# A change to a kernel

A Trainium2 kernel in Tile. Each change is traced through the code before it is run; then its result is given, and at the end why.

## The inputs

From the reference program:

~~~python
D_MODEL = 1024
BATCH = 1
SEQ = 512
DEPTH = 2
N_META = 16
N_A = DEPTH // 2
N_B = DEPTH - N_A
N_HEADS = 8
HEAD_DIM = D_MODEL // N_HEADS
D_FF = 2816
CONV_WIDTH = 3
BLOCK = 128
PAD = (-N_META) % BLOCK
LN_EPS = 1e-5
DEEPNORM_ALPHA = (2 * DEPTH) ** 0.25
DEEPNORM_BETA = (8 * DEPTH) ** -0.25
NEG_INF = -1e30
kernel_name = "yoco_shortconv_fox_macaron_deepnorm"
_drawn_inputs = setup_inputs
def setup_inputs(seed: int = 0) -> dict:
    key = jax.random.key(seed)
    ks = jax.random.split(key, 20)
    f32 = jnp.float32
    def nrm(k, shape, scale):
        return jax.random.normal(k, shape, f32) * scale
    d_s = D_MODEL ** -0.5
    f_s = D_FF ** -0.5
    x = nrm(ks[0], (BATCH, SEQ, D_MODEL), 1.0)
    meta = nrm(ks[1], (N_META, D_MODEL), 1.0)
    ffn1_wg = nrm(ks[2], (DEPTH, D_MODEL, D_FF), d_s)
    ffn1_wu = nrm(ks[3], (DEPTH, D_MODEL, D_FF), d_s)
    ffn1_wd = nrm(ks[4], (DEPTH, D_FF, D_MODEL), f_s * DEEPNORM_BETA)
    ffn2_wg = nrm(ks[5], (DEPTH, D_MODEL, D_FF), d_s)
    ffn2_wu = nrm(ks[6], (DEPTH, D_MODEL, D_FF), d_s)
    ffn2_wd = nrm(ks[7], (DEPTH, D_FF, D_MODEL), f_s * DEEPNORM_BETA)
    ln_gain = 1.0 + nrm(ks[8], (DEPTH, 3, D_MODEL), 0.02)
    ln_bias = nrm(ks[9], (DEPTH, 3, D_MODEL), 0.02)
    conv_w_in = nrm(ks[10], (N_A, D_MODEL, 3 * D_MODEL), d_s)
    conv_w = nrm(ks[11], (N_A, CONV_WIDTH, D_MODEL), CONV_WIDTH ** -0.5)
    conv_w_out = nrm(ks[12], (N_A, D_MODEL, D_MODEL), d_s * DEEPNORM_BETA)
    w_k = nrm(ks[13], (D_MODEL, D_MODEL), d_s)
    w_v = nrm(ks[14], (D_MODEL, D_MODEL), d_s * DEEPNORM_BETA)
    w_f = nrm(ks[15], (D_MODEL, N_HEADS), d_s * 0.5)
    kv_w = jnp.concatenate([w_k, w_v, w_f], axis=1)
    f_bias = 3.0 + nrm(ks[16], (N_HEADS,), 0.5)
    attn_w_q = nrm(ks[17], (N_B, D_MODEL, D_MODEL), d_s)
    attn_w_o = nrm(ks[18], (N_B, D_MODEL, D_MODEL), d_s * DEEPNORM_BETA)
    return {"x": x, "meta": meta,
            "ffn1_wg": ffn1_wg, "ffn1_wu": ffn1_wu, "ffn1_wd": ffn1_wd,
            "ffn2_wg": ffn2_wg, "ffn2_wu": ffn2_wu, "ffn2_wd": ffn2_wd,
            "ln_gain": ln_gain, "ln_bias": ln_bias,
            "conv_w_in": conv_w_in, "conv_w": conv_w, "conv_w_out": conv_w_out,
            "kv_w": kv_w, "f_bias": f_bias,
            "attn_w_q": attn_w_q, "attn_w_o": attn_w_o}
def setup_inputs(seed=0):
    import zlib
    import numpy as np
    out = dict(_drawn_inputs(seed))
    spreads = {}
    factors = {'meta': 10.935, 'f_bias': 26.624, 'attn_w_q': 2.986}
    for name, (base, spread) in spreads.items():
        noise = np.random.default_rng([zlib.crc32(name.encode()), seed]).standard_normal(out[name].shape)
        drawn = base * np.exp(spread * noise) if base else spread * noise
        out[name] = __import__('jax').numpy.asarray(drawn.astype(out[name].dtype))
    for name, factor in factors.items():
        out[name] = (out[name] * factor).astype(out[name].dtype)
    return out
~~~

## The kernel

This version passes the check below. Parts that the changes do not touch are left out, as marked.

~~~python
import math
from contextlib import ExitStack
import concourse.bass as bass
import concourse.tile as tile
from concourse import mybir
from concourse.masks import make_identity
from concourse._compat import with_exitstack
F32 = mybir.dt.float32
F32R = mybir.dt.float32r
I32 = mybir.dt.int32
AF = mybir.ActivationFunctionType
ALU = mybir.AluOpType
AX = mybir.AxisListType
PSUM = bass.MemoryType.PSUM
DRAM = bass.MemoryType.DRAM
P = 128
D = 1024
KD = D // P
S = 512
M = 16
T = S + M
FF = 2816
NF = FF // P
H = 8
DEPTH = 2
ALPHA = (2 * DEPTH) ** 0.25
EPS = 1e-5
NEG = -1e30
QSCALE = 1.0 / math.sqrt(P)
CHUNKS = ((0, 4), (4, 6), (10, 6), (16, 6))
LEAD = 3
LAG = (5, 7)
SOON = 600
AHEAD = 3
SPAN = (((0, 264), (264, 264)), ((16, 256), (272, 256), (16, 512)))
HW = 264
KH = KD // 2
@with_exitstack
def trunk_kernel(
    ctx: ExitStack,
    tc: tile.TileContext,
    x, meta,
    ffn1_wg, ffn1_wu, ffn1_wd, ffn2_wg, ffn2_wu, ffn2_wd,
    ln_gain, ln_bias, conv_w_in, conv_w, conv_w_out, kv_w, f_bias,
    attn_w_q, attn_w_o, out,
):
    nc = tc.nc
    cpool = ctx.enter_context(tc.tile_pool(name="cpool", bufs=1))
    act = ctx.enter_context(tc.tile_pool(name="act", bufs=1))
    xp = ctx.enter_context(tc.tile_pool(name="xp", bufs=14))
    hid = ctx.enter_context(tc.tile_pool(name="hid", bufs=12))
    rawp = ctx.enter_context(tc.tile_pool(name="rawp", bufs=3))
    wp = ctx.enter_context(tc.tile_pool(name="wp", bufs=5))
    gup = ctx.enter_context(tc.tile_pool(name="gup", bufs=8))
    nrm = ctx.enter_context(tc.tile_pool(name="nrm", bufs=1))
    tiny = ctx.enter_context(tc.tile_pool(name="tiny", bufs=2))
    dram = ctx.enter_context(tc.tile_pool(name="dram", bufs=1, space=DRAM))
    psp = ctx.enter_context(tc.tile_pool(name="psp", bufs=8, space=PSUM))
    def psum(name):
        return psp.tile([P, 512], F32, tag="ps", name=name)
    def htile(name, dtype=F32R):
        return hid.tile([P, T], dtype, tag="h", name=name)
    def gtile(name, n=T, dtype=F32):
        return gup.tile([P, T + 2], dtype, tag="g", name=name)[:, :n]
    def xtile(name, dtype=F32R):
        return xp.tile([P, KH, HW], dtype, tag="x", name=name)
    ident = cpool.tile([P, P], F32, name="ident")
    make_identity(nc, ident)
    ones_pre = cpool.tile([P, P], F32R, name="ones_pre")
    nc.gpsimd.memset(ones_pre.bitcast(F32), 1.0 / P)
    ones_all = cpool.tile([P, P], F32, name="ones_all")
    nc.gpsimd.memset(ones_all, 1.0 / D)
    tri = cpool.tile([P, P], F32, name="tri")
# ... lines 74 to 78 left out
    vecs = cpool.tile([P, 120], F32, name="vecs")
    fbias = cpool.tile([H, 1], F32, name="fbias")
    cqT = cpool.tile([P, 4, H], F32, name="cqT")
    y = act.tile([P, KD, T], F32, name="y")
    k_dram = dram.tile([H, P, T], F32, name="k_dram")
    v_dram = dram.tile([H, P, 5 * P], F32, name="v_dram")
    c_dram = dram.tile([H, T], F32, name="c_dram")
    def cols(t, h, layer):
        o, w = SPAN[layer][h]
        return t[:, :, o:o + w]
    def split_w(src, shape, home=None):
        n = math.prod(shape)
        if home:
            wh, wl = (home(t).rearrange("p k c -> p (k c)")[:, :KD * P] for t in ("wh", "wl"))
        else:
            wh = wp.tile([P, KD * P], F32R, tag="wh", name="wh")
            wl = wp.tile([P, KD * P], F32R, tag="wl", name="wl")
        if len(shape) == 3:
            a, b = (t[:, :n].rearrange("p (j k n) -> p j k n", j=shape[0], k=shape[1]) for t in (wh, wl))
        else:
            a, b = (t[:, :n].rearrange("p (k n) -> p k n", k=shape[0]) for t in (wh, wl))
        nc.scalar.copy(a, src)
        nc.vector.tensor_tensor(b, src, a.bitcast(F32), ALU.subtract)
        return a, b
    class Weights:
        def __init__(self, w_ap, r0, kn, c0, n):
            self.a, self.r0, self.kn, self.c0, self.n = w_ap, r0, kn, c0, n
            self.raw, self.got, self.home = {}, {}, {}
        def load(self, m):
            g = m // 2
            if g not in self.raw:
                raw = rawp.tile([P, KD, 256], F32, tag="raw", name="raw")
                self.raw[g] = raw
                c = self.c0 + g * 256
                nc.sync.dma_start(
                    raw[:, :self.kn, :],
                    self.a[self.r0:self.r0 + self.kn * P, c:c + 256].rearrange("(k p) n -> p k n", p=P))
            return self.raw[g]
        def __call__(self, m):
            if m not in self.got:
                raw = self.load(m)
                g = m - m % 2
                if self.kn <= KH:
                    src = raw[:, :self.kn, :].rearrange("p k (j n) -> p j k n", j=2)
                    wh, wl = split_w(src, (2, self.kn, P))
                    for j in range(2):
                        self.got[g + j] = wh[:, j], wl[:, j]
                else:
                    self.got[m] = split_w(
                        raw[:, :self.kn, (m - g) * P:(m - g + 1) * P], (self.kn, P), self.home.get(m))
            return self.got[m]
    class Quads:
        def __init__(self, aps):
            self.aps, self.raws, self.got, self.home = aps, {}, {}, {}
        def load(self, half):
            if half not in self.raws:
                raw = rawp.tile([P, KD, 256], F32, tag="raw", name="raw")
                raw = raw.rearrange("p (j k) n -> p j k n", j=2)
                self.raws[half] = raw
                for j, a in enumerate(self.aps):
                    nc.sync.dma_start(
                        raw[:, j], a[half * KH * P:(half + 1) * KH * P, :].rearrange(
                            "(k p) n -> p k n", p=P))
            return self.raws[half]
        def part(self, m, half):
            return self.load(half)[:, :, :, m * P:(m + 1) * P]
        def sums(self):
            if "s" in self.got:
                return
            s = wp.tile([P, KD * P], F32, tag="ws", bufs=1, name="s")
            s = s.rearrange("p (j k n) -> p j k n", j=2, k=KH)
            self.got["s"] = s
            a11, a21, a22 = self.part(0, 0), self.part(1, 0), self.part(1, 1)
            nc.vector.tensor_tensor(s, a21, a22, ALU.add)
            nc.vector.tensor_tensor(a21, a11, a21, ALU.add)
            nc.vector.tensor_tensor(a11, a11, s, ALU.add)
        def __call__(self, name):
            if name not in self.got:
                if name[0] == "s":
                    self.sums()
                if name == "s4":
                    a12 = self.part(0, 1)
                    nc.vector.tensor_tensor(a12, a12, self.part(0, 0), ALU.add)
                src = {"a11": lambda: self.part(0, 0), "a12": lambda: self.part(0, 1),
                       "a21": lambda: self.part(1, 0), "a22": lambda: self.part(1, 1), "s1": lambda: self.got["s"],
                       "s2": lambda: self.part(0, 0), "s3": lambda: self.part(1, 0),
                       "s4": lambda: self.part(0, 1)}[name]()
                self.got[name] = split_w(src, (2, KH, P), self.home.get(name))
            return self.got[name]
    waiting = []
    def later(n, fn):
        waiting.append([n, fn])
    def tick():
        for entry in waiting:
# ... lines 173 to 177 left out
    def flush():
        while waiting:
            tick()
    def gemms(jobs, ks, start=True, stop=True, chained=False):
        for k in ks:
            for ps, (wh, wl), (rh, rl) in jobs:
                for j, (a, b) in enumerate(((wl, rh), (wh, rl), (wh, rh))):
                    nc.tensor.matmul(
                        ps, lhsT=a[:, k, :], rhs=b(k),
                        start=start and k == ks[0] and j == 0,
                        stop=stop and k == ks[-1] and j == 2, skip_group_check=chained)
                tick()
    def run(units):
        gemms([job for jobs, _ in units for job in jobs], range(KD))
        for _, finish in units:
            finish()
    def split_x(dst_h, dst_l, src32):
        nc.scalar.copy(dst_h, src32)
        nc.vector.tensor_tensor(dst_l, src32, dst_h.bitcast(F32), ALU.subtract)
    class Plain:
        def __init__(self, layer):
            self.layer = layer
            self.q = {}
        def made(self, h, m):
            w = SPAN[self.layer][h][1]
            yv = cols(y, h, self.layer)
            key = (m // KH, h)
            if key not in self.q:
                self.q[key] = xtile("xh"), xtile("xl")
            a, b = self.q[key]
            k = m % KH
            split_x(a[:, k:k + 2, :w], b[:, k:k + 2, :w], yv[:, m:m + 2, :])
        def sums(self):
            pass
        def operands(self, h):
            w = SPAN[self.layer][h][1]
            return tuple(
                (lambda k, i=i: self.q[k // KH, h][i][:, k % KH, :w]) for i in range(2))
    class Mixed:
        def __init__(self, layer):
            self.layer = layer
            self.w = SPAN[layer][0][1]
            self.q = {}
        def tiles(self, name, k):
            if name == "b12":
                for t in ("xh", "xl"):
                    self.q[name, t, k] = htile(t)[:, :2 * self.w].rearrange("p (k c) -> p k c", k=2)
                return tuple(self.q[name, t, k] for t in ("xh", "xl"))
            if name not in self.q:
                self.q[name] = xtile("xh"), xtile("xl")
            return tuple(t[:, k:k + 2, :self.w] for t in self.q[name])
        def part(self, i, j, k):
            return cols(y, j, self.layer)[:, i * KH + k:i * KH + k + 2, :]
        def made(self, h, m):
            i, k = m // KH, m % KH
            split_x(*self.tiles(f"b{i + 1}{h + 1}", k), self.part(i, h, k))
        def sums(self):
            b = self.part
            w = self.w
            new = lambda n: gtile(n, 2 * w).rearrange("p (k c) -> p k c", k=2)
            t = {}
            for k in range(0, KH, 2):
                t1 = new("t1")
                nc.vector.tensor_tensor(t1, b(0, 0, k), b(0, 1, k), ALU.subtract)
                split_x(*self.tiles("t1", k), t1)
            for k in range(0, KH, 2):
                t3, t2 = new("t3"), new("t2")
                nc.vector.tensor_tensor(t3, b(1, 1, k), b(0, 1, k), ALU.subtract)
                nc.vector.scalar_tensor_tensor(t2, b(0, 0, k), -1.0, t3, ALU.mult, ALU.subtract)
                split_x(*self.tiles("t2", k), t2)
                t[k] = t2, t3
            for k in range(0, KH, 2):
                split_x(*self.tiles("t3", k), t[k][1])
            for k in range(0, KH, 2):
                t4, t2 = new("t4"), t[k][0]
                nc.vector.scalar_tensor_tensor(t4, t2, -1.0, b(1, 0, k), ALU.mult, ALU.subtract)
                split_x(*self.tiles("t4", k), t4)
        def __getitem__(self, name):
            if name == "b12":
                return tuple(
                    (lambda k, t=t: self.q["b12", t, k - k % 2][:, k % 2, :]) for t in ("xh", "xl"))
            a, b = self.q[name]
            return (lambda k: a[:, k, :self.w]), (lambda k: b[:, k, :self.w])
# ... lines 261 to 270 left out
    class Norm:
        def __init__(self, layer, i, eps, to):
            self.layer, self.i, self.eps, self.to = layer, i, eps, to
            self.s1, self.s2, self.sq, self.early = {}, {}, {}, {}
        def tmp(self, h, tag, bufs=2):
            w = SPAN[self.layer][h][1]
            return nrm.tile([P, HW], F32, tag=tag, bufs=bufs, name=tag)[:, :w]
        def pre(self, h, scale):
            yv = cols(y, h, self.layer)
            w = yv.shape[2]
            first = nrm.tile([P, HW], F32R, tag="first", bufs=1, name="first")[:, :w]
# ... lines 282 to 298 left out
        def add(self, h, m, gather):
            if h not in self.s2:
                self.early.setdefault(h, []).append((m, gather))
                return
            gather()
            yv = cols(y, h, self.layer)
            if m == 1:
                self.s1[h] = self.tmp(h, "s1")
            sq = self.tmp(h, "sq", 3)
            nc.scalar.activation(sq, yv[:, m, :], AF.Square)
            if m == KD - 1:
                self.sq[h] = sq
                return
            nc.gpsimd.tensor_tensor(
                self.s1[h], yv[:, 0, :] if m == 1 else self.s1[h], yv[:, m, :], ALU.add)
            nc.gpsimd.tensor_tensor(self.s2[h], self.s2[h], sq, ALU.add)
# ... lines 315 to 325 left out
        def finish(self, h, pd, pv):
            yv = cols(y, h, self.layer)
            w = yv.shape[2]
            v = self.tmp(h, "v", 1)
            nc.scalar.activation(v, pd, AF.Square)
            nc.vector.scalar_tensor_tensor(v, pv, self.eps, v, ALU.add, ALU.subtract)
            r, a = self.tmp(h, "r", 1), self.tmp(h, "a", 1)
            rsqrt(v, r, a)
            b = self.tmp(h, "b", 1)
            nc.vector.scalar_tensor_tensor(b, pd, -1.0, r, ALU.mult, ALU.mult)
            rb, bb = (t.unsqueeze(1).broadcast_to([P, 2, w]) for t in (r, b))
            for m in range(0, KD, 2):
                ym = yv[:, m:m + 2, :]
                nc.vector.tensor_tensor(ym, ym, rb, ALU.mult)
                nc.vector.tensor_tensor(ym, ym, bb, ALU.add)
                for j in range(m, m + 2):
                    c = self.i * KD + j
                    nc.scalar.activation(
                        yv[:, j, :], yv[:, j, :], AF.Identity,
                        scale=vecs[:, c:c + 1], bias=vecs[:, 48 + c:49 + c])
                self.to.made(h, m)
    def lagged(n, head, layer, group=1, tail=0):
        seq = [[(m, h) for m in range(g, min(g + group, head))]
               for h in range(2) for g in range(0, head, group)]
        for m in range(head, n):
            seq += [[(m, 0)], [(m, 1)]] if layer == 0 or m >= n - tail else [[(m, 2)]]
        return seq
    def products(seq, w, kn, operands, opened, layer, first=3):
        ks = list(range(kn - 2)) + [kn - 1, kn - 2]
        pss = {}
        def part(m, h, ks, start):
            if start:
                pss[m, h] = psum("pd_")[:, :SPAN[layer][h][1]]
            gemms([(pss[m, h], w(m), operands(h))], ks, start=start, stop=ks[-1] == kn - 2)
        if opened:
            first = 0
        for m, h in seq[:first]:
            part(m, h, ks[:-1], True)
        for n, (m, h) in enumerate(seq):
            if (m, h) in opened:
                pss[m, h] = opened[m, h]
                gemms([(pss[m, h], w(m), operands(h))], [kn - 1], start=False)
            elif n < first:
                part(m, h, ks[-1:], False)
            else:
                part(m, h, ks, True)
            yield (m, h), pss.pop((m, h))
    def down(layer, w, kn, operands, first, norm, scale, opened=None):
        if norm:
            seq = [(m, h) for g in (range(LEAD), range(LEAD, KD)) for h in range(2) for m in g]
        else:
            seq = [mh for g in lagged(KD, 0, layer) for mh in g]
        if opened:
            seq = [(0, 1), (0, 0), (1, 1)] + [mh for mh in seq if mh not in ((0, 1), (0, 0), (1, 1))]
        for (m, h), ps in products(seq, w, kn, operands, opened or {}, layer):
            ym = cols(y, h, layer)[:, m, :]
            if norm and m > 0:
                norm.add(h, m, lambda ym=ym, ps=ps: nc.vector.tensor_tensor(ym, ym, ps, ALU.add))
            elif first:
                nc.vector.scalar_tensor_tensor(ym, ym, scale, ps, ALU.mult, ALU.add)
            else:
                nc.vector.tensor_tensor(ym, ym, ps, ALU.add)
            if norm:
                if m == 0:
                    norm.pre(h, scale if first else None)
                if m == KD - 1:
                    later(LAG[h], lambda h=h: norm.post(h))
    class Unit:
        def __init__(self, quads, xs, outs):
            self.quads, self.xs, self.w = quads, xs, xs.w
            self.outs = outs
            self.t = {}
        def bank(self, name):
            self.t[name] = [psum(f"p{name}{j}")[:, :self.w] for j in range(2)]
        def product(self, bank, left, right, start):
            if start:
                self.bank(bank)
# ... lines 403 to 406 left out
        def out(self, j, m, h):
            if (j, m) not in self.t:
                self.t[j, m] = self.outs[j](m)
            o, w = h * self.w, self.w
            return self.t[j, m][:, o:o + w]
        def p1(self):
            self.product("b", "a11", "b11", True)
            for j in range(2):
                nc.scalar.copy(self.out(j, 0, 0), self.t["b"][j])
        def p2(self):
            self.product("a", "a12", "b21", True)
            for j in range(2):
                o = self.out(j, 0, 0)
                nc.vector.tensor_tensor(o, self.t["a"][j], o, ALU.add)
        def p5(self):
            self.product("c", "s1", "t1", True)
        def p6(self):
            self.product("b", "s2", "t2", False)
            for j in range(2):
                nc.scalar.copy(self.out(j, 0, 1), self.t["b"][j])
        def p7(self):
            self.product("b", "s3", "t3", False)
            for j in range(2):
                o = self.out(j, 1, 1)
                nc.scalar.copy(o, self.t["b"][j])
                nc.vector.scalar_tensor_tensor(
                    o, o, -1.0, self.t["c"][j], ALU.mult, ALU.subtract)
        def p4(self):
            self.product("b", "a22", "t4", False)
        def p3(self):
            self.product("c", "s4", "b22", False)
            for j in range(2):
                o = self.out(j, 0, 1)
                nc.vector.tensor_tensor(o, self.t["c"][j], o, ALU.add)
    class Direct:
        def __init__(self, quads, xs):
            self.quads, self.xs, self.w = quads, xs, xs.w
            quads.home = {"a11": xtile}
        def half(self, h, finish):
            ps = {(j, m): psum(f"pc{j}{m}")[:, :self.w] for m in range(2) for j in range(2)}
            for n in range(2):
                for m in range(2):
                    wh, wl = self.quads(f"a{m + 1}{n + 1}")
                    for j in range(2):
                        gemms([(ps[j, m], (wh[:, j], wl[:, j]), self.xs[f"b{n + 1}{h + 1}"])],
                              range(KH), start=n == 0, stop=n == 1, chained=True)
            for m in range(2):
                finish(m, h, ps[0, m], ps[1, m])
    def run_units(units, finish, direct=None, after=None):
        if direct:
            for h in range(2):
                units[0].half(h, direct)
            if after:
                after(0)
        i0 = int(direct is not None)
        units[i0].p1()
        units[i0].p2()
        for i, u in list(enumerate(units))[i0:]:
            nxt = units[i + 1] if i + 1 < len(units) else None
            u.p5()
            u.p6()
            u.p7()
            if nxt:
                nxt.p1()
            u.p4()
            u.p3()
            finish(i, u)
            if after:
                after(i)
            if nxt:
                nxt.p2()
    def ffn(layer, wg, wu, wd, ln, xs, to, last=None, ready=None, fresh=True):
        norm = Norm(layer, ln, 4 * EPS, to) if not last else None
        o0, w = SPAN[xs.layer][0][0], xs.w
        for c, (f0, fn) in enumerate(CHUNKS):
            hh, hl = {}, {}
            def split_h(j, a, src, hh=hh, hl=hl):
                if j not in hh:
                    hh[j], hl[j] = htile("hh"), htile("hl")
                n = src.shape[1]
                split_x(hh[j][:, o0 + a:o0 + a + n], hl[j][:, o0 + a:o0 + a + n], src)
            def finish(i, u, split_h=split_h):
                g = [u.t[0, m] for m in range(2)]
                v = [u.t[1, m] for m in range(2)]
                nc.scalar.activation(g[1][:, :w], u.t["b"][0], AF.Silu, scale=-1.0)
                nc.scalar.activation(g[1][:, w:2 * w], g[1][:, w:2 * w], AF.Silu)
                nc.vector.scalar_tensor_tensor(
                    g[1][:, :w], u.t["b"][1], -1.0, g[1][:, :w], ALU.mult, ALU.mult)
                nc.vector.tensor_tensor(g[1][:, w:2 * w], g[1][:, w:2 * w], v[1][:, w:2 * w], ALU.mult)
                split_h(2 * i + 1, 0, g[1][:, :2 * w])
                nc.scalar.activation(g[0][:, :2 * w], g[0][:, :2 * w], AF.Silu)
                nc.vector.tensor_tensor(g[0][:, :2 * w], g[0][:, :2 * w], v[0][:, :2 * w], ALU.mult)
                split_h(2 * i, 0, g[0][:, :2 * w])
            def direct(m, h, pg, pu, split_h=split_h):
                sg = gtile("sg", w)
                nc.scalar.activation(sg, pg, AF.Silu)
                nc.vector.tensor_tensor(sg, sg, pu, ALU.mult)
                split_h(m, h * w, sg)
            units = []
            for i in range(fn // 2):
                c0 = (f0 + 2 * i) * P
                q = ready if ready and not (c or i) else Quads([a[:, c0:c0 + 256] for a in (wg, wu)])
                if c or i or not fresh:
                    units.append(Unit(q, xs, [lambda m: gtile("g"), lambda m: gtile("u")]))
                else:
                    units.append(Direct(q, xs))
            run_units(units, finish, direct if fresh and c == 0 else None)
            def operands(h, hh=hh, hl=hl):
                o, w = SPAN[layer][h]
                return (lambda k: hh[k][:, o:o + w]), (lambda k: hl[k][:, o:o + w])
            wts = Weights(wd, f0 * P, fn, 0, KD)
            if last and c == len(CHUNKS) - 1:
                wts.home = {m: xtile for m in range(5, KD)}
                last(wts, fn, operands)
                return
            down(layer, wts, fn, operands, c == 0,
                 norm if c == len(CHUNKS) - 1 else None, 2 * ALPHA)
    ctx.enter_context(tc.manual_schedule(engines={mybir.EngineType.PE}))
    xs0 = Mixed(0)
    first = Quads([a[0][:, :256] for a in (ffn1_wg, ffn1_wu)])
    half = D // 2
    rows = ((0, P), (P, 120), (248, P), (376, P), (504, 8))
    mt = [htile("mt", F32)[:M, :half] for _ in range(2)]
    for j in range(2):
        nc.sync.dma_start(mt[j], meta[:, j * half:(j + 1) * half])
    xt = []
    for i, (r0, n) in enumerate(rows):
        xt.append([htile("xt", F32)[:n, :half] for _ in range(2)])
        for j in range(2):
            nc.sync.dma_start(xt[-1][j], x[0, r0:r0 + n, j * half:(j + 1) * half])
# ... lines 537 to 544 left out
    def turn_x(h):
        c0, w = SPAN[0][h]
        for m in range(KD):
            ps = psum("pt")
            parts = [(mt, M)] if h == 0 else []
            parts += [(xt[i], rows[i][1]) for i in ((0, 1) if h == 0 else (2, 3, 4))]
            o = 0
            for src, n in parts:
                nc.tensor.transpose(
                    out=ps[:, o:o + n], in_=src[m // KH][:, (m % KH) * P:(m % KH + 1) * P],
                    identity=ident[:n, :n])
                o += n
            nc.scalar.copy(y[:, m, c0:c0 + w], ps[:, :w])
            if m % 2:
                xs0.made(h, m - 1)
        if h == 1:
            xs0.sums()
    def turn_vecs():
        ps = psum("pvec")
        nc.tensor.transpose(out=ps[:, :120], in_=vr, identity=ident[:120, :120])
        nc.vector.tensor_copy(vecs, ps[:, :120])
    turn_x(0)
    later(KD, lambda: turn_x(1))
    later(8 * KD, turn_vecs)
    xc = Plain(0)
    ffn(0, ffn1_wg[0], ffn1_wu[0], ffn1_wd[0], 0, xs0, xc, ready=first)
    w_in = [Weights(conv_w_in[0], 0, KD, j * D, KD) for j in range(3)]
    zh, zl = {}, {}
    us = {}
    def ztile(d, i, name):
        if i not in d:
            if i < 6:
                d[i] = htile(name)
            else:
                t = xtile(name).rearrange("p k c -> p (k c)")
                d[6], d[7] = t[:, :T], t[:, T:2 * T]
        return d[i]
    def conv_u(i, h):
        o, w = SPAN[0][h]
        pc, pv = (psum(n)[:, :w] for n in ("pcc", "pcv"))
        def finish():
            if h == 0:
                us[i] = gtile("us", T + 2)
                nc.gpsimd.memset(us[i][:, 0:2], 0.0)
            cs = gtile("cs", w)
            nc.scalar.copy(cs, pc)
            nc.vector.tensor_tensor(us[i][:, 2 + o:2 + o + w], cs, pv, ALU.mult)
        xo = xc.operands(h)
        return [(pc, w_in[1](i), xo), (pv, w_in[2](i), xo)], finish
    def conv_b(i, h):
        o, w = SPAN[0][h]
        pb = psum("pcb")[:, :w]
        def finish():
            u = us[i]
            tap = lambda j: vecs[:, 96 + j * KD + i:96 + j * KD + i + 1]
            z = gtile("z", w)
            nc.scalar.mul(z, u[:, o:o + w], tap(0))
            for j in (1, 2):
                nc.vector.scalar_tensor_tensor(
                    z, u[:, o + j:o + j + w], tap(j), z, ALU.mult, ALU.add)
            nc.vector.tensor_tensor(z, z, pb, ALU.mult)
            split_x(ztile(zh, i, "zh")[:, o:o + w], ztile(zl, i, "zl")[:, o:o + w], z)
        return [(pb, w_in[0](i), xc.operands(h))], finish
    for part, i, h in (
            (conv_u, 0, 0), (conv_u, 1, 0), (conv_b, 0, 0), (conv_u, 0, 1), (conv_b, 0, 1),
            (conv_u, 1, 1), (conv_b, 1, 0), (conv_b, 1, 1)):
        run([part(i, h)])
    for i in range(2, KD):
        for h in range(2):
            run([conv_u(i, h), conv_b(i, h)])
    def z_operands(h):
        o, w = SPAN[0][h]
        return (lambda k: zh[k][:, o:o + w]), (lambda k: zl[k][:, o:o + w])
    xs1 = Mixed(0)
    down(0, Weights(conv_w_out[0], 0, KD, 0, KD), KD, z_operands, True,
         Norm(0, 1, EPS, xs1), ALPHA)
    xs2 = Mixed(0)
    ffn(0, ffn2_wg[0], ffn2_wu[0], ffn2_wd[0], 2, xs1, xs2)
    def turn_v(head, vT):
        vk, vm = gtile("vk", 4 * P), tiny.tile([M, P], F32, tag="vm", name="vm")
        pt = psum("pvt")
        for t in range(4):
            nc.tensor.transpose(
                out=pt[:, t * P:(t + 1) * P], in_=vT[:, t * P:(t + 1) * P], identity=ident)
        nc.vector.tensor_copy(vk, pt)
        pm = psum("pvm")
        nc.tensor.transpose(out=pm[:M, :P], in_=vT[:, 4 * P:T], identity=ident)
        nc.vector.tensor_copy(vm, pm[:M, :P])
        nc.gpsimd.dma_start(
            v_dram[head, :, 0:4 * P].rearrange("p (t d) -> p t d", d=P),
            vk.rearrange("p (t d) -> p t d", d=P))
        nc.gpsimd.dma_start(v_dram[head, 0:M, 4 * P:5 * P], vm)
    def kv_store(i, m, kT, vT):
        head = 2 * i + m
        nc.gpsimd.dma_start(k_dram[head], kT)
        later(KD, lambda: turn_v(head, vT))
    def kv_done(i, u):
        for j in range(2):
            nc.scalar.mul(u.out(j, 1, 0), u.t["b"][j], -1.0)
        for m in range(2):
            kv_store(i, m, u.t[0, m], u.t[1, m])
# ... lines 646 to 648 left out
        for j, ps in enumerate(pss):
# ... lines 650 to 654 left out
    c_keep = nrm.tile([H, T], F32, name="c_keep")
    def gates(i):
        if i != 1:
            return
        fr = tiny.tile([P, KD, H], F32, tag="fr", bufs=1, name="fr")
        nc.gpsimd.dma_start(fr, kv_w[:, 2 * D:2 * D + H].rearrange("(k p) n -> p k n", p=P))
        fh = wp.tile([P, KD * P], F32R, tag="wh", name="fh").rearrange("p (k n) -> p k n", k=KD)
        fl = wp.tile([P, KD * P], F32R, tag="wl", name="fl").rearrange("p (k n) -> p k n", k=KD)
        nc.gpsimd.memset(fh.bitcast(F32), 0.0)
        nc.gpsimd.memset(fl.bitcast(F32), 0.0)
        fn = wp.tile([P, KD * P], F32R, tag="wh", name="fn").rearrange("p (k n) -> p k n", k=KD)
        fm = wp.tile([P, KD * P], F32R, tag="wl", name="fm").rearrange("p (k n) -> p k n", k=KD)
# ... lines 667 to 684 left out
        nc.scalar.activation(e, e, AF.Exp, scale=-1.0)
# ... lines 686 to 688 left out
        nc.vector.tensor_tensor(q2, q, q, ALU.mult)
        nc.vector.tensor_scalar(acc, q2, 1.0 / 17, None, ALU.mult)
        for n in (15, 13, 11, 9, 7, 5, 3):
            nc.vector.scalar_tensor_tensor(acc, acc, 1.0 / n, q2, ALU.add, ALU.mult)
        nc.vector.scalar_tensor_tensor(acc, acc, 1.0, q, ALU.add, ALU.mult)
        nc.vector.tensor_scalar(z, z, 0.0, None, ALU.min)
        nc.vector.scalar_tensor_tensor(z, acc, -2.0, z, ALU.mult, ALU.add)
        nc.vector.memset(e, 1.0)
        nc.vector.tensor_tensor_scan(c_keep, e, z, 0.0, ALU.mult, ALU.add)
        nc.gpsimd.dma_start(c_dram, c_keep)
    kv_units = []
    for i in range(H // 2):
        q = Quads([kv_w[:, j * D + i * 256:j * D + (i + 1) * 256] for j in range(2)])
        kv_units.append(Unit(
            q, xs2, [lambda m: htile("kT", F32), lambda m: htile("vT", F32)])
            if i else Direct(q, xs2))
    run_units(kv_units, kv_done, kv_direct, gates)
    def turn_c():
        for t in range(4):
            pt = psum("pct")
            nc.tensor.transpose(
                out=pt[:, :H], in_=c_keep[:, M + t * P:M + (t + 1) * P], identity=ident[:H, :H])
            nc.vector.tensor_copy(cqT[:, t, :], pt[:, :H])
    later(20 * KD, turn_c)
    xq = Plain(1)
    ffn(1, ffn1_wg[1], ffn1_wu[1], ffn1_wd[1], 3, xs2, xq, fresh=False)
    opened = {}
    o_w = Weights(attn_w_o[0], 0, KD, 0, KD)
    q_w = Weights(attn_w_q[0], 0, KD, 0, H)
    qs, kts, vts, cks, ss, pTs, oh, ol = ({} for _ in range(8))
    def fetch(head):
        kts[head] = gtile("kt")
        nc.sync.dma_start(kts[head], k_dram[head])
        vt, v4 = gtile("vt", 4 * P), tiny.tile([M, P], F32, tag="v4", bufs=4, name="v4")
        vts[head] = vt, v4
        nc.sync.dma_start(
            vt.rearrange("p (t d) -> p t d", d=P),
            v_dram[head, :, 0:4 * P].rearrange("p (t d) -> p t d", d=P))
        nc.sync.dma_start(v4, v_dram[head, 0:M, 4 * P:5 * P])
        cks[head] = gtile("ck")
        nc.sync.dma_start(cks[head], c_dram[head:head + 1, :].broadcast_to([P, T]))
    def project(heads, parts):
        def unit(head, part):
            o, w = SPAN[1][part]
            ps = psum("pq")[:, :w]
            def finish():
                if part == 0:
                    qs[head] = htile("q", F32)
                nc.scalar.mul(qs[head][:, o:o + w], ps, QSCALE)
            return [(ps, q_w(head), xq.operands(part))], finish
        run([unit(head, part) for head in heads for part in parts])
    def scores(head):
# ... lines 741 to 744 left out
        for t in range(4):
# ... lines 746 to 757 left out
            mx = tiny.tile([P, 1], F32, tag="mx", bufs=4, name="mx")
            nc.vector.tensor_reduce(mx, s, AX.X, ALU.max, negate=True)
            sm = tiny.tile([P, 1], F32, tag="sm", bufs=4, name="sm")
# ... lines 761 to 764 left out
    def turn(head):
        pT = [wp.tile([P, KD * P], F32, tag=tag, name="pT").rearrange("p (j q) -> p j q", j=2)
              for tag in ("wh", "wl")]
        for j in range(1, 4):
            nc.gpsimd.memset(pT[j // 2][:, j % 2, j * P - M:j * P], 0.0)
        pE = tiny.tile([M, M], F32, tag="pE", bufs=2, name="pE")
        pm = psum("ppm")
        for t, s in enumerate(ss.pop(head)):
            n = (t + 1) * P
            pt = psum("ppt")
            for j in range(t + 1):
                nc.tensor.transpose(
                    out=pt[:, j * P:(j + 1) * P], in_=s[:, j * P:(j + 1) * P],
                    identity=ident)
            for b in range(0, t + 1, 2):
                c = min(2, t + 1 - b)
                nc.scalar.copy(
                    pT[b // 2][:, 0:c, t * P:n],
                    pt[:, b * P:(b + c) * P].rearrange("p (j q) -> p j q", q=P))
            nc.tensor.transpose(out=pm[:M, t * P:n], in_=s[:, n:n + M], identity=ident)
        for t in range(4):
            q = slice((t + 1) * P - M, (t + 1) * P)
            rest = pE if t == 3 else pT[(t + 1) // 2][:M, (t + 1) % 2, q]
            nc.vector.tensor_copy(rest, pm[:M, q])
        pTs[head] = pT, pE
# ... lines 790 to 797 left out
    def mix(head):
        (pT, pE), (vt, v4) = pTs.pop(head), vts[head]
        po = psum("po")
        for j in range(4):
            q0 = max(0, j * P - M)
            nc.tensor.matmul(
                po[:, q0:S], lhsT=vt[:, j * P:(j + 1) * P], rhs=pT[j // 2][:, j % 2, q0:S],
                start=j == 0, stop=False)
        nc.tensor.matmul(po[:, S - M:S], lhsT=v4, rhs=pE, start=False, stop=True)
        split_x(otile(oh, head, "oh")[:, M:], otile(ol, head, "ol")[:, M:], po)
    def o_operands(h):
        o, w = SPAN[1][h]
        return (lambda k: oh[k][:, o:o + w]), (lambda k: ol[k][:, o:o + w])
    def ahead(ks):
        for m in range(AHEAD):
            if ks[0] == 0:
                opened[m, 0] = psum("po_")[:, :SPAN[1][0][1]]
            gemms([(opened[m, 0], o_w(m), o_operands(0))], ks, start=ks[0] == 0, stop=False)
# ... lines 816 to 840 left out
    step(6)
    ahead([3])
    step(7)
    ahead([4])
    turn(6)
    ahead([5])
    mix(6)
    turn(7)
    ahead([6])
    mix(7)
    xs3 = Mixed(1)
    down(1, o_w, KD, o_operands, True, Norm(1, 4, EPS, xs3), ALPHA, opened)
    def last(w, kn, operands):
        gain, bias = (
            xtile(n, F32).rearrange("p k c -> p (k c)")[:, :D] for n in ("gain", "bias"))
        nc.gpsimd.dma_start(gain, ln_gain[1, 2:3, :].broadcast_to([P, D]))
        nc.gpsimd.dma_start(bias, ln_bias[1, 2:3, :].broadcast_to([P, D]))
        for h in range(2):
            yv = cols(y, h, 1)
            pt = {}
            st = tiny.tile([P, 2, 2, 6], F32, tag="st", name="st")
            def turn(m, yv=yv, pt=pt, st=st):
                g = m // 4
                for t in range(2):
                    if m % 4 == 0:
                        pt[t, g] = psum("pout")
                    nc.tensor.transpose(
                        out=pt[t, g][:, (m % 4) * P:(m % 4 + 1) * P],
                        in_=yv[:, m, t * P:(t + 1) * P], identity=ident)
                    if m % 4 == 3:
                        nc.vector.bn_stats(out=st[:, t, g, :], in_=pt[t, g])
            def finish(h=h, pt=pt, st=st):
                mv = tiny.tile([P, 2, 2], F32, tag="mv", name="mv")
                for t in range(2):
                    nc.vector.bn_aggr(out=mv[:, t, :], in_=st[:, t, :, :])
                v, r, a = (tiny.tile([P, 2], F32, tag=n, name=n) for n in "vra")
                nc.vector.tensor_scalar(v, mv[:, :, 1], 4 * EPS, None, ALU.add)
                rsqrt(v, r, a)
                for t in range(2):
                    for g in range(2):
                        o = gtile("o", 512)
                        c = slice(g * 512, (g + 1) * 512)
                        nc.vector.scalar_tensor_tensor(
                            o, pt[t, g], mv[:, t, 0:1], gain[:, c], ALU.subtract, ALU.mult)
                        nc.vector.scalar_tensor_tensor(
                            o, o, r[:, t:t + 1], bias[:, c], ALU.mult, ALU.add)
                        r0 = (2 * h + t) * P
                        nc.sync.dma_start(out[0, r0:r0 + P, c], o)
            for (m, _), ps in products(
                    [(m, h) for m in range(KD)], w, kn, operands, {}, 1, 0 if h else 3):
                nc.vector.tensor_tensor(yv[:, m, :], yv[:, m, :], ps, ALU.add)
                later(4 + kn * max(0, 3 - m) * h, lambda m=m, turn=turn: turn(m))
            later(KD // 2, finish)
        flush()
    ffn(1, ffn2_wg[1], ffn2_wu[1], ffn2_wd[1], 5, xs3, None, last=last)
_INS = [
    "x", "meta", "ffn1_wg", "ffn1_wu", "ffn1_wd", "ffn2_wg", "ffn2_wu", "ffn2_wd",
    "ln_gain", "ln_bias", "conv_w_in", "conv_w", "conv_w_out", "kv_w", "f_bias",
    "attn_w_q", "attn_w_o",
]
_OUTS = [((1, 512, 1024), "float32")]
def kernel(**inputs):
    import numpy as _np
    import concourse.bacc as _bacc
    import concourse.tile as _tile
    from concourse import mybir as _mybir
    from concourse.bass_utils import run_bass_kernel_spmd as _run
    nc = _bacc.Bacc("TRN2", target_bir_lowering=False, num_devices=1)
    arrays, args = {}, []
    for name in _INS:
        a = _np.ascontiguousarray(inputs[name])
        arrays[f"in_{name}_dram"] = a
        args.append(nc.dram_tensor(f"in_{name}_dram", a.shape, _mybir.dt.from_np(a.dtype), kind="ExternalInput").ap())
    for i, (shape, dtype) in enumerate(_OUTS):
        dt = _mybir.dt.from_np(_np.dtype(dtype))
        args.append(nc.dram_tensor(f"out_{i}_dram", shape, dt, kind="ExternalOutput").ap())
# ... lines 917 to 919 left out
    got = tuple(r.results[0][f"out_{i}_dram"] for i in range(len(_OUTS)))
    return got[0]
~~~

## The check

Each version is built for the chip and then run in the instruction-level simulator with its race detector on. The run must end, and the outputs must be finite and agree with the reference within bounds. A version can fail by a data race, a semaphore race, a deadlock, NaN or inf, wrong values, a read of memory that it has not written, or a refusal by the build. The simulator fills memory that was never written with NaN and refuses most reads of bytes that still belong to an earlier tile. Tile gives a tile its slot at its first write; tiles of one tag take their slots in the order in which the code first writes them, while other ready work may be reordered; a deadlock over slots is found when the kernel is built.

## Change 1, to the kernel above

~~~diff
--- before.py
+++ after.py
@@ -1,5 +1,5 @@
 import math
-from contextlib import ExitStack
+from contextlib import ExitStack, nullcontext
 import concourse.bass as bass
 import concourse.tile as tile
 from concourse import mybir
@@ -29,7 +29,7 @@
 QSCALE = 1.0 / math.sqrt(P)
 CHUNKS = ((0, 4), (4, 6), (10, 6), (16, 6))
 LEAD = 3
-LAG = (5, 7)
+LAG = (4, 5)
 SOON = 600
 AHEAD = 3
 SPAN = (((0, 264), (264, 264)), ((16, 256), (272, 256), (16, 512)))
@@ -86,6 +86,9 @@
     def cols(t, h, layer):
         o, w = SPAN[layer][h]
         return t[:, :, o:o + w]
+    newest = []
+    def behind():
+        return tc.issue_after(newest[-1].ins) if newest else nullcontext()
     def split_w(src, shape, home=None):
         n = math.prod(shape)
         if home:
@@ -98,7 +101,8 @@
         else:
             a, b = (t[:, :n].rearrange("p (k n) -> p k n", k=shape[0]) for t in (wh, wl))
         nc.scalar.copy(a, src)
-        nc.vector.tensor_tensor(b, src, a.bitcast(F32), ALU.subtract)
+        with behind():
+            nc.vector.tensor_tensor(b, src, a.bitcast(F32), ALU.subtract)
         return a, b
     class Weights:
         def __init__(self, w_ap, r0, kn, c0, n):
@@ -128,8 +132,8 @@
                         raw[:, :self.kn, (m - g) * P:(m - g + 1) * P], (self.kn, P), self.home.get(m))
             return self.got[m]
     class Quads:
-        def __init__(self, aps):
-            self.aps, self.raws, self.got, self.home = aps, {}, {}, {}
+        def __init__(self, aps, home=None):
+            self.aps, self.raws, self.got, self.home = aps, {}, {}, home
         def load(self, half):
             if half not in self.raws:
                 raw = rawp.tile([P, KD, 256], F32, tag="raw", name="raw")
@@ -149,21 +153,23 @@
             s = s.rearrange("p (j k n) -> p j k n", j=2, k=KH)
             self.got["s"] = s
             a11, a21, a22 = self.part(0, 0), self.part(1, 0), self.part(1, 1)
-            nc.vector.tensor_tensor(s, a21, a22, ALU.add)
-            nc.vector.tensor_tensor(a21, a11, a21, ALU.add)
-            nc.vector.tensor_tensor(a11, a11, s, ALU.add)
+            with behind():
+                nc.vector.tensor_tensor(s, a21, a22, ALU.add)
+                nc.vector.tensor_tensor(a21, a11, a21, ALU.add)
+                nc.vector.tensor_tensor(a11, a11, s, ALU.add)
         def __call__(self, name):
             if name not in self.got:
                 if name[0] == "s":
                     self.sums()
                 if name == "s4":
                     a12 = self.part(0, 1)
-                    nc.vector.tensor_tensor(a12, a12, self.part(0, 0), ALU.add)
+                    with behind():
+                        nc.vector.tensor_tensor(a12, a12, self.part(0, 0), ALU.add)
                 src = {"a11": lambda: self.part(0, 0), "a12": lambda: self.part(0, 1),
                        "a21": lambda: self.part(1, 0), "a22": lambda: self.part(1, 1), "s1": lambda: self.got["s"],
                        "s2": lambda: self.part(0, 0), "s3": lambda: self.part(1, 0),
                        "s4": lambda: self.part(0, 1)}[name]()
-                self.got[name] = split_w(src, (2, KH, P), self.home.get(name))
+                self.got[name] = split_w(src, (2, KH, P), self.home)
             return self.got[name]
     waiting = []
     def later(n, fn):
@@ -193,7 +199,7 @@
             finish()
     def split_x(dst_h, dst_l, src32):
         nc.scalar.copy(dst_h, src32)
-        nc.vector.tensor_tensor(dst_l, src32, dst_h.bitcast(F32), ALU.subtract)
+        return nc.vector.tensor_tensor(dst_l, src32, dst_h.bitcast(F32), ALU.subtract)
     class Plain:
         def __init__(self, layer):
             self.layer = layer
@@ -206,7 +212,7 @@
                 self.q[key] = xtile("xh"), xtile("xl")
             a, b = self.q[key]
             k = m % KH
-            split_x(a[:, k:k + 2, :w], b[:, k:k + 2, :w], yv[:, m:m + 2, :])
+            return split_x(a[:, k:k + 2, :w], b[:, k:k + 2, :w], yv[:, m:m + 2, :])
         def sums(self):
             pass
         def operands(self, h):
@@ -230,16 +236,19 @@
             return cols(y, j, self.layer)[:, i * KH + k:i * KH + k + 2, :]
         def made(self, h, m):
             i, k = m // KH, m % KH
-            split_x(*self.tiles(f"b{i + 1}{h + 1}", k), self.part(i, h, k))
+            return split_x(*self.tiles(f"b{i + 1}{h + 1}", k), self.part(i, h, k))
         def sums(self):
             b = self.part
             w = self.w
             new = lambda n: gtile(n, 2 * w).rearrange("p (k c) -> p k c", k=2)
             t = {}
+            self.left("a11")
+            self.left("a12")
             for k in range(0, KH, 2):
                 t1 = new("t1")
                 nc.vector.tensor_tensor(t1, b(0, 0, k), b(0, 1, k), ALU.subtract)
                 split_x(*self.tiles("t1", k), t1)
+            self.left("s1")
             for k in range(0, KH, 2):
                 t3, t2 = new("t3"), new("t2")
                 nc.vector.tensor_tensor(t3, b(1, 1, k), b(0, 1, k), ALU.subtract)
@@ -343,7 +352,8 @@
                     nc.scalar.activation(
                         yv[:, j, :], yv[:, j, :], AF.Identity,
                         scale=vecs[:, c:c + 1], bias=vecs[:, 48 + c:49 + c])
-                self.to.made(h, m)
+                last = self.to.made(h, m)
+            newest.append(last)
     def lagged(n, head, layer, group=1, tail=0):
         seq = [[(m, h) for m in range(g, min(g + group, head))]
                for h in range(2) for g in range(0, head, group)]
@@ -370,14 +380,20 @@
             else:
                 part(m, h, ks, True)
             yield (m, h), pss.pop((m, h))
-    def down(layer, w, kn, operands, first, norm, scale, opened=None):
+    def down(layer, w, kn, operands, first, norm, scale, opened=None, ahead=None):
         if norm:
             seq = [(m, h) for g in (range(LEAD), range(LEAD, KD)) for h in range(2) for m in g]
         else:
             seq = [mh for g in lagged(KD, 0, layer) for mh in g]
         if opened:
             seq = [(0, 1), (0, 0), (1, 1)] + [mh for mh in seq if mh not in ((0, 1), (0, 0), (1, 1))]
-        for (m, h), ps in products(seq, w, kn, operands, opened or {}, layer):
+        for m in range(KD):
+            w.load(m)
+        for n, ((m, h), ps) in enumerate(products(seq, w, kn, operands, opened or {}, layer)):
+            if ahead and n == 2 * LEAD:
+                for m_ in range(KD):
+                    w(m_)
+                ahead()
             ym = cols(y, h, layer)[:, m, :]
             if norm and m > 0:
                 norm.add(h, m, lambda ym=ym, ps=ps: nc.vector.tensor_tensor(ym, ym, ps, ALU.add))
@@ -441,7 +457,6 @@
     class Direct:
         def __init__(self, quads, xs):
             self.quads, self.xs, self.w = quads, xs, xs.w
-            quads.home = {"a11": xtile}
         def half(self, h, finish):
             ps = {(j, m): psum(f"pc{j}{m}")[:, :self.w] for m in range(2) for j in range(2)}
             for n in range(2):
@@ -452,8 +467,11 @@
                               range(KH), start=n == 0, stop=n == 1, chained=True)
             for m in range(2):
                 finish(m, h, ps[0, m], ps[1, m])
+    def first_four(quads):
+        return lambda: [quads(n) for n in ("a11", "a21", "a12", "a22")]
     def run_units(units, finish, direct=None, after=None):
         if direct:
+            units[0].xs.left = units[1].quads
             for h in range(2):
                 units[0].half(h, direct)
             if after:
@@ -475,7 +493,7 @@
                 after(i)
             if nxt:
                 nxt.p2()
-    def ffn(layer, wg, wu, wd, ln, xs, to, last=None, ready=None, fresh=True):
+    def ffn(layer, wg, wu, wd, ln, xs, to, last=None, ready=None, ahead=None):
         norm = Norm(layer, ln, 4 * EPS, to) if not last else None
         o0, w = SPAN[xs.layer][0][0], xs.w
         for c, (f0, fn) in enumerate(CHUNKS):
@@ -505,12 +523,13 @@
             units = []
             for i in range(fn // 2):
                 c0 = (f0 + 2 * i) * P
-                q = ready if ready and not (c or i) else Quads([a[:, c0:c0 + 256] for a in (wg, wu)])
-                if c or i or not fresh:
+                fresh = ready and not (c or i)
+                q = ready if fresh else Quads([a[:, c0:c0 + 256] for a in (wg, wu)])
+                if not fresh:
                     units.append(Unit(q, xs, [lambda m: gtile("g"), lambda m: gtile("u")]))
                 else:
                     units.append(Direct(q, xs))
-            run_units(units, finish, direct if fresh and c == 0 else None)
+            run_units(units, finish, direct if ready and c == 0 else None)
             def operands(h, hh=hh, hl=hl):
                 o, w = SPAN[layer][h]
                 return (lambda k: hh[k][:, o:o + w]), (lambda k: hl[k][:, o:o + w])
@@ -520,10 +539,11 @@
                 last(wts, fn, operands)
                 return
             down(layer, wts, fn, operands, c == 0,
-                 norm if c == len(CHUNKS) - 1 else None, 2 * ALPHA)
+                 norm if c == len(CHUNKS) - 1 else None, 2 * ALPHA, None,
+                 ahead if c == len(CHUNKS) - 1 else None)
     ctx.enter_context(tc.manual_schedule(engines={mybir.EngineType.PE}))
     xs0 = Mixed(0)
-    first = Quads([a[0][:, :256] for a in (ffn1_wg, ffn1_wu)])
+    first = Quads([a[0][:, :256] for a in (ffn1_wg, ffn1_wu)], xtile)
     half = D // 2
     rows = ((0, P), (P, 120), (248, P), (376, P), (504, 8))
     mt = [htile("mt", F32)[:M, :half] for _ in range(2)]
@@ -564,11 +584,15 @@
         nc.tensor.transpose(out=ps[:, :120], in_=vr, identity=ident[:120, :120])
         nc.vector.tensor_copy(vecs, ps[:, :120])
     turn_x(0)
+    first_four(first)()
     later(KD, lambda: turn_x(1))
     later(8 * KD, turn_vecs)
     xc = Plain(0)
-    ffn(0, ffn1_wg[0], ffn1_wu[0], ffn1_wd[0], 0, xs0, xc, ready=first)
     w_in = [Weights(conv_w_in[0], 0, KD, j * D, KD) for j in range(3)]
+    for j in (1, 2):
+        w_in[j].home = {0: xtile}
+    ffn(0, ffn1_wg[0], ffn1_wu[0], ffn1_wd[0], 0, xs0, xc, ready=first,
+        ahead=lambda: (w_in[1](0), w_in[2](0)))
     zh, zl = {}, {}
     us = {}
     def ztile(d, i, name):
@@ -611,15 +635,20 @@
         run([part(i, h)])
     for i in range(2, KD):
         for h in range(2):
-            run([conv_u(i, h), conv_b(i, h)])
+            run([conv_u(i, h)])
+            run([conv_b(i, h)])
     def z_operands(h):
         o, w = SPAN[0][h]
         return (lambda k: zh[k][:, o:o + w]), (lambda k: zl[k][:, o:o + w])
     xs1 = Mixed(0)
+    f2 = Quads([a[0][:, :256] for a in (ffn2_wg, ffn2_wu)], xtile)
     down(0, Weights(conv_w_out[0], 0, KD, 0, KD), KD, z_operands, True,
-         Norm(0, 1, EPS, xs1), ALPHA)
+         Norm(0, 1, EPS, xs1), ALPHA, ahead=first_four(f2))
     xs2 = Mixed(0)
-    ffn(0, ffn2_wg[0], ffn2_wu[0], ffn2_wd[0], 2, xs1, xs2)
+    kv_quads = [
+        Quads([kv_w[:, j * D + i * 256:j * D + (i + 1) * 256] for j in range(2)], None if i else xtile)
+        for i in range(H // 2)]
+    ffn(0, ffn2_wg[0], ffn2_wu[0], ffn2_wd[0], 2, xs1, xs2, ready=f2, ahead=first_four(kv_quads[0]))
     def turn_v(head, vT):
         vk, vm = gtile("vk", 4 * P), tiny.tile([M, P], F32, tag="vm", name="vm")
         pt = psum("pvt")
@@ -697,8 +726,7 @@
         nc.vector.tensor_tensor_scan(c_keep, e, z, 0.0, ALU.mult, ALU.add)
         nc.gpsimd.dma_start(c_dram, c_keep)
     kv_units = []
-    for i in range(H // 2):
-        q = Quads([kv_w[:, j * D + i * 256:j * D + (i + 1) * 256] for j in range(2)])
+    for i, q in enumerate(kv_quads):
         kv_units.append(Unit(
             q, xs2, [lambda m: htile("kT", F32), lambda m: htile("vT", F32)])
             if i else Direct(q, xs2))
@@ -711,10 +739,11 @@
             nc.vector.tensor_copy(cqT[:, t, :], pt[:, :H])
     later(20 * KD, turn_c)
     xq = Plain(1)
-    ffn(1, ffn1_wg[1], ffn1_wu[1], ffn1_wd[1], 3, xs2, xq, fresh=False)
+    q_w = Weights(attn_w_q[0], 0, KD, 0, H)
+    q_w.home = {m: xtile for m in range(2)}
+    ffn(1, ffn1_wg[1], ffn1_wu[1], ffn1_wd[1], 3, xs2, xq, ahead=lambda: (q_w(0), q_w(1)))
     opened = {}
     o_w = Weights(attn_w_o[0], 0, KD, 0, KD)
-    q_w = Weights(attn_w_q[0], 0, KD, 0, H)
     qs, kts, vts, cks, ss, pTs, oh, ol = ({} for _ in range(8))
     def fetch(head):
         kts[head] = gtile("kt")
@@ -849,7 +878,8 @@
     ahead([6])
     mix(7)
     xs3 = Mixed(1)
-    down(1, o_w, KD, o_operands, True, Norm(1, 4, EPS, xs3), ALPHA, opened)
+    f4 = Quads([a[1][:, :256] for a in (ffn2_wg, ffn2_wu)], xtile)
+    down(1, o_w, KD, o_operands, True, Norm(1, 4, EPS, xs3), ALPHA, opened, first_four(f4))
     def last(w, kn, operands):
         gain, bias = (
             xtile(n, F32).rearrange("p k c -> p (k c)")[:, :D] for n in ("gain", "bias"))
@@ -892,7 +922,7 @@
                 later(4 + kn * max(0, 3 - m) * h, lambda m=m, turn=turn: turn(m))
             later(KD // 2, finish)
         flush()
-    ffn(1, ffn2_wg[1], ffn2_wu[1], ffn2_wd[1], 5, xs3, None, last=last)
+    ffn(1, ffn2_wg[1], ffn2_wu[1], ffn2_wd[1], 5, xs3, None, last=last, ready=f4)
 _INS = [
     "x", "meta", "ffn1_wg", "ffn1_wu", "ffn1_wd", "ffn2_wg", "ffn2_wu", "ffn2_wd",
     "ln_gain", "ln_bias", "conv_w_in", "conv_w", "conv_w_out", "kv_w", "f_bias",
~~~

### Trace

1. The diff, hunk by hunk.
- `LAG` (5,7) to (4,5): `norm.post` fires fewer ticks after the last gather.
- `newest`, `behind()`: NoSync ordering edges on VectorE in `split_w`, `Quads.sums` and the `s4` add.
- `Quads(aps, home)`: every split of a homed Quads goes to tag "x" (pool `xp`, bufs=14), no longer only `a11`.
- `split_x` and `made` return the subtract; `Norm.finish` appends it to `newest`.
- `Mixed.sums` calls `self.left("a11")`, `("a12")`, `("s1")`: tags wh, wl (bufs=5), ws (1), raw (3).
- `down`: loads all raw groups first; at `n == 2*LEAD` splits all weights and calls `ahead()`.
- `Direct` no longer sets a home; `first_four`; `run_units` sets `xs.left`.
- `ffn`: `fresh` replaced by `ready`, `ahead` passed for the last chunk.
- Call sites: `first`, `f2`, `kv_quads[0]`, `f4`, `w_in[1..2](0)`, `q_w(0..1)` pre-split into "x"; conv runs separated.

2. Is `xs.left` set before `sums` runs? `later(KD, lambda: turn_x(1))` fires on the eighth tick, inside `units[0].half(0)`, after `units[0].xs.left = units[1].quads`. For xs1, xs2, xs3 the call to `sums` is not printed; post and tick are left out. The ticks after `later(LAG[1])` are counted: (7,1) is the last product of `down`, so those 5 ticks fall inside the next `half(0)`, after `left` is set. For xs2 that `run_units` is the kv one. `later(LAG[0])` at n=10 leaves 5 products of ticks, enough for 4.

3. Do four up-front loads exceed raw's 3 slots? `for m in range(KD): w.load(m)` gives g=0..3. Load 3 waits on the release of g0, read by splits `w(0)`, `w(1)`. With kn=4 one split serves both; with kn=6 or 8 two splits. These need two wh slots, whose earlier holders at the ffn downs are gate/up splits whose matmuls precede the down matmuls on PE. The DMA waits on splits that wait on nothing later. The three earlier raw holders at the ffn downs (previous Quads halves) are split before `down` starts. No cycle.

4. wh pressure at n=6. `seq` with a norm is (0,0),(1,0),(2,0),(0,1),(1,1),(2,1),(3,0)...(7,0),(3,1)...(7,1). At n=6 the product (3,0) is already traced and w0..w2 have no later reader. Live: w3..w7, exactly 5 pairs. w5, w6, w7 take slots of w0, w1, w2. Raw is then fully released for the two halves that `ahead` loads. With `opened`, seq starts (0,1),(0,0),(1,1),(1,0),(2,0),(2,1),(3,0): the same count.

5. "x" slots at the start. `turn_x(0)` makes b11 and b21: 4. `first_four(first)`: 8 tiles, total 12. Each holds `[:, :KD*P]` = 1024 of 1056 columns, and shape (2,KH,P) is 1024. `turn_x(1)`: b12 goes to htile, b22 takes 2, total 14. `sums` then wants t1..t4, 8 more. These wait for the release of first's a11, a21, a12, a22, last read in `half(1)`. `half(1)` reads b12 and b22, written before t1 in code order. PE runs `half(1)` before p5, which first reads t1. The 8 freed slots match the 8 wanted. What remains is whether the waiting t1 split blocks ACT or DVE ahead of `direct`'s Silu; only PE is pinned by `manual_schedule`, and other ready work may be reordered. `half(0)` holds 4 banks and `half(1)` 4, which is 8, but `turn_x(1)` takes `pt` banks during `half(0)`, each released by its own copy, so 4 are free again.

6. `gup` during the wait: `sums` alone wants t1 twice, t3/t2 twice, 6 tiles of tag "g", then two t4, total 8 for bufs=8. Tag order: `sums` fires during `half(0)`, so its "g" tiles are first written before `sg` of `half(0)`'s finish. Can these starve `sg`? t1 (2 tiles) stay live until their split gets "x" slots, after `half(1)` matmuls on a11. t2, t3 (4 tiles) need only y and are written at once. t4 (2 tiles) read t2 and y and are written once they have "g" slots. That is 8 from `sums` alone, `sg` behind them. The slots return after `half(1)` matmuls: n=0, m=0 reads a11 last, which frees 2 "x" slots, t1 splits, 2 "g" slots return. Those matmuls need PSUM banks.

7. PSUM for `half(1)`. `half(0)` holds 4 banks until `sg` exists; `half(1)` needs pc00, pc10 for a11, and 4 banks are free at the first ffn, unless others live. In later layers the norm's pd and pv for h=1 are released by `finish`, before `made`. So a11's last read runs, t1 splits, `sg` proceeds. The chain closes, with no spare "g" slot, provided no other "g" tile is live.

8. wh in `sums`: `left` takes a11, a12, s1 of unit 1, three pairs. In later layers w3..w7 are done by then. Raw: `first` halves are released after `first_four`; unit 1 takes two. `Quads.sums` overwrites a11 in place after its split, ordered by the tile's read history. a12 is split before `s4` modifies it, a22 is never modified.

9. "x" at each `ahead`.
- ffn1 layer 0: xs0 is dead after the last units; 4 for w_in, then xc 8, total 12. ztile takes 2 more (i=6 for zh, zl): 14.
- conv `down`: xc and w_in homes dead, z holds 2 until (7,1). f2 takes 8: 10; xs1 h=0 takes 4: 14. b22 comes after (7,1) and takes z's slots. It fits exactly.
- ffn2 layer 0: xs1 dead; 8 + 4 + 2 = 14, then step 5's pattern.
- ffn1 layer 1: xs2 (14) dead at the last `down`; q_w 4, xq 8: 12.
- attention `down`: xq dead after `project`; otile is left out, so its "x" use cannot be counted. If it held 2 like ztile, the conv count applies.
- `last`: xs3's 14 are dead before homes 5..7 and gain, bias.

10. `behind()` edges. A split traced later waits on `newest[-1]`, an earlier-traced subtract. Could that subtract depend on the later split? `newest[-1]` at `ahead` is from an earlier norm, if there is one. finish(0) is traced after n=10, while `w(4..7)` and `first_four` are traced at n=6, so they do not wait on it. `left` splits wait on finish(1), whose inputs precede. Edges point backward in trace order only.

11. kv unit: `kv_direct` is left out; kT, vT use "h" with b12's 4 tiles, unchanged. ffn1 layer 1 has no `ready`, so all Units, as before; `xs2.sums` ran once. Operands of the added instructions are SBUF from partition 0, on the same engines as the existing splits. No pool size changes. Separate conv runs lower PSUM use; `conv_b(i,h)` still follows `conv_u(i,h)`.

12. Weighing. No printed line gives a fault certain on every schedule. The risk is a slot deadlock: "x" sits at 14 of 14 and "g" at 8 of 8. The riskiest access is the t1 split into "x", released by the a11 matmuls of `half(1)`, which need only b12 and free banks, and `made` writes b12 before `sums`. The forecast is a pass, with deadlock at build as the alternative.

Verdict before the run: it passes the check (chance of passing: 62 in 100).

### Result

The version passed the check. It also gave the right result on a Trainium2 chip.

## Why change 1 passed

A near version deadlocked:

~~~text
DeadlockException: Deadlock detected!
Tile raw_290 (needed by I-291, InstDMACopy from kernel.py::143) is waiting for a slot of tag 'raw' (without tag= or offset=, a tile's tag is its name) of pool 'rawp' (bufs=3); all of that tag's slots are held by raw_122, raw_137, raw_283.
Tile xh_337 (needed by I-339, InstTensorCopy from kernel.py::201) is waiting for a slot of tag 'x' of pool 'xp' (bufs=14); all of that tag's slots are held by wh_201, wl_202, xh_155, xh_181, xh_267, xh_299, xh_319, xh_329, xl_156, xl_182, xl_268, xl_300, xl_320, xl_330.
If the tiles on a line above must be live at the same time, raise bufs= for their tag or give some of them another tag.
[cut]
~~~

From that version to this one:

~~~diff
--- before.py
+++ after.py
@@ -585,4 +585,5 @@
         nc.vector.tensor_copy(vecs, ps[:, :120])
     turn_x(0)
+    first_four(first)()
     later(KD, lambda: turn_x(1))
     later(8 * KD, turn_vecs)
~~~

The place where the near version fails is tag "x" (`bufs=14`) at the kernel's start. Tiles of one tag take slots in the order the code first writes them (the check's rule), so a matmul must never wait for a tile behind a full pool whose holders wait for that matmul.

`first_four(first)()` writes all 8 homed tiles right after b11 and b21 (4): 12. `turn_x(1)` adds b22: 14. t1..t4 queue behind tiles that the two `half` calls free by reading existing tiles only.

Without the line, `half(0)` splits lazily. At n=0, m=0 only a11 exists; its two gemms give 2 × 4 = 8 ticks, so `later(KD, lambda: turn_x(1))` fires there. Code order becomes b11, b21, a11, b22, t1, t2, t3: 7 pairs, 14 slots, with t4 fifteenth. The message agrees: holders are one wh/wl pair and six xh/xl pairs, and `xh_337`, likely t4, waits. a21 comes after t4, PE needs it next in `half(0)`, and a11 is freed only in `half(1)`. The raw line likely follows from this: a21, a12 and a22 of `first` stay unsplit, so both its halves stay held, and `self.left("a12")` needs a fourth slot of 3.

The passing original homed only a11 (`quads.home = {"a11": xtile}`); a21, a12, a22 went to wh/wl and never queued behind t4. Later Direct units get the same early split through `ahead=first_four(...)`.

The trace in hindsight. Step 5 decided it: 4 + 8 + 2 = 14 "x" slots, with the 8 slots for t1..t4 released by `half(1)`. It did not ask what the order would be without `first_four(first)()`. 

Step 2 rested on the left-out `post` and `tick` for when `sums` fires. Step 9 guessed `otile`'s "x" use, step 11 rested on the left-out `kv_direct`, and step 7 assumed no other live "g" tile or bank. The build finding no deadlock settles these slot doubts, including "g" at 8 of 8 and the attention `down`.

To carry over. When a change moves lazily created tiles into a tag that is already full, list that tag's first writes in code order, including callbacks that fire mid-loop. Check that every tile needed to release a slot comes before the first tile that must wait.
